# A change to a kernel

A Trainium2 kernel in Tile. Each change is traced through the code before it is run; then its result is given, and at the end why.

## The inputs

From the reference program:

~~~python
D_MODEL = 2048
BATCH = 1
SEQ = 512
DEPTH = 1
GRID_W = 64
CTX_LEN = 256
FOURIER_GROUPS = 4
FOURIER_GROUP_W = 128
FOURIER_W = FOURIER_GROUPS * FOURIER_GROUP_W
MLA_HEADS = 8
Q_RANK = 512
KV_RANK = 256
QK_NOPE = 128
QK_ROPE = 64
QK_HEAD = QK_NOPE + QK_ROPE
V_HEAD = 128
ROPE_THETA = 10000.0
AXIS_PAIRS = QK_ROPE // 4
Q_BLOCK = 128
CONV_W = 512
CONV_K = 3
N_BRANCH = 3
D_FF = ((8 * D_MODEL // 3 + 255) // 256) * 256
N_MOD = 6
RMS_EPS = 1e-6
OFF_F = 0
OFF_CQ = OFF_F + FOURIER_W
OFF_CKV = OFF_CQ + Q_RANK
OFF_KR = OFF_CKV + KV_RANK
OFF_CX = OFF_KR + QK_ROPE
OFF_CB = OFF_CX + CONV_W
OFF_CC = OFF_CB + CONV_W
OFF_G = OFF_CC + CONV_W
N_IN = OFF_G + N_BRANCH * D_MODEL
kernel_name = "hybrid_fourier_mla_shortconv_dit"
_first_inputs = setup_inputs
_narrow_inputs = setup_inputs
~~~

The reference program's inputs, by name, type and shape:

~~~text
x: float32 [1, 512, 2048]
c: float32 [1, 2048]
ctx: float32 [1, 256, 2048]
c_ctx: float32 [2048]
w_ada: float32 [1, 2048, 12288]
b_ada: float32 [1, 12288]
norm_mix: float32 [1, 2048]
norm_ffn: float32 [1, 2048]
w_in: float32 [1, 2048, 9024]
b_gate: float32 [1, 6144]
q_a_norm: float32 [1, 512]
kv_a_norm: float32 [1, 256]
w_uq: float32 [1, 512, 1536]
w_ukv: float32 [1, 256, 2048]
q_norm: float32 [1, 192]
k_norm: float32 [1, 192]
w_f_out: float32 [1, 512, 2048]
w_mla_out: float32 [1, 1024, 2048]
conv_w: float32 [1, 3, 512]
w_conv_out: float32 [1, 512, 2048]
w_out: float32 [1, 2048, 2048]
w_ffn_gate: float32 [1, 2048, 5632]
w_ffn_up: float32 [1, 2048, 5632]
w_ffn_down: float32 [1, 5632, 2048]
~~~

## The kernel

This version passes the check below.

~~~python
import math
from contextlib import ExitStack
import concourse.bass as bass
import concourse.tile as tile
from concourse import mybir
from concourse.masks import make_identity
from concourse._compat import with_exitstack
F32 = mybir.dt.float32
F32R = mybir.dt.float32r
BF16 = mybir.dt.bfloat16
AF = mybir.ActivationFunctionType
ALU = mybir.AluOpType
AX = mybir.AxisListType
PS = bass.MemoryType.PSUM
DR = bass.MemoryType.DRAM
P = 128
T = 512
D = 2048
KT = D // P
NCTX = 256
DFF = 5632
H = 8
NOPE = 128
ROPE = 64
KEYS = T + NCTX
OFF_CQ, OFF_CKV, OFF_CX, OFF_CB, OFF_CC, OFF_G = 512, 1024, 1344, 1856, 2368, 2880
EPS = 1e-6
@with_exitstack
def hybrid_block(ctx: ExitStack, tc: tile.TileContext, I, out):
    nc = tc.nc
    mul, add, sub = ALU.mult, ALU.add, ALU.subtract
    w_ada, w_in = I["w_ada"][0], I["w_in"][0]
    w_uq, w_ukv = I["w_uq"][0], I["w_ukv"][0]
    const = ctx.enter_context(tc.tile_pool(name="const", bufs=1))
    tmp = ctx.enter_context(tc.tile_pool(name="tmp", bufs=3))
    small = ctx.enter_context(tc.tile_pool(name="small", bufs=2))
    ypool = ctx.enter_context(tc.tile_pool(name="ypool", bufs=8))
    dram = ctx.enter_context(tc.tile_pool(name="dram", bufs=1, space=DR))
    def t2(name="t2"):
        return tmp.tile([P, 512], F32, tag="t2", name=name)
    def yt(name, dt):
        return ypool.tile([P, 2, 512], dt, tag="yt", name=name)
    def tk(t):
        return slice(t * P, (t + 1) * P)
    def split_load(src, a, n):
        raw = stage.tile([P, a, n], F32, tag="raw", name="raw")
        nc.sync.dma_start(raw, src)
        hi = stage.tile([P, a, n], F32R, tag="whi", name="whi")
        lo = stage.tile([P, a, n], F32R, tag="wlo", name="wlo")
        nc.scalar.copy(hi, raw)
        nc.vector.tensor_tensor(lo, raw, hi.bitcast(F32), op=sub)
        return hi, lo
    def wblk(w, k0, nk, c0, n):
        return split_load(w[k0 * P:(k0 + nk) * P, c0:c0 + n].rearrange("(k p) n -> p k n", p=P), nk, n)
    def mm3(ps, a, b, start, stop):
        nc.tensor.matmul(ps, a[0], b[0], start=start, stop=False)
        nc.tensor.matmul(ps, a[1], b[0], start=False, stop=False)
        nc.tensor.matmul(ps, a[0], b[1], start=False, stop=stop)
    def split_to(hi, lo, src):
        nc.scalar.copy(hi, src)
        nc.vector.tensor_tensor(lo, src, hi.bitcast(F32), op=sub)
    ident = const.tile([P, P], F32, name="ident")
    make_identity(nc, ident)
    ones = const.tile([P, P], F32, name="ones")
    nc.vector.memset(ones, 1.0)
    sel = const.tile([P, 2, P], F32R, name="sel")
    nc.gpsimd.memset(sel.bitcast(F32), 0.0)
    for i in range(2):
        nc.scalar.copy(sel[:, i, i:i + 1], ones[:, :1])
    mhalf = const.tile([P, 8], F32, name="mhalf")
    nc.vector.memset(mhalf, -0.5)
    cols = const.tile([P, P], F32, name="cols")
    cols2 = const.tile([P, P], F32, name="cols2")
    C_C, C_CC, C_NM, C_NF, C_BG, C_QA, C_KVA, C_QN, C_KN = 0, 16, 32, 48, 64, 112, 116, 118, 119
    C2_BA, C2_CW = 0, 96
    def rsq(dst, v):
        nc.gpsimd.tensor_tensor(dst, v, mhalf[:, :v.shape[-1]], op=ALU.pow)
    silc = const.tile([P, 32], F32, name="silc")
    modc = const.tile([P, 4, 16], F32, name="modc")
    a2 = const.tile([P, 16], F32, name="a2")
    AL = const.tile([P, KT, 2], F32, name="AL")
    SH = const.tile([P, KT, 2], F32, name="SH")
    gqk = const.tile([P, 1], F32, name="gqk")
    st_q = const.tile([P, 4], F32, name="st_q")
    rcq = const.tile([P, 4], F32, name="rcq")
    rcq2 = const.tile([P, 4], F32, name="rcq2")
    st_kv = const.tile([P, 6], F32, name="st_kv")
    rkv = const.tile([P, 6], F32, name="rkv")
    rkv2 = const.tile([P, 6], F32, name="rkv2")
    krss = const.tile([P, 6], F32, name="krss")
    krot = const.tile([P, 6, ROPE], F32, name="krot")
    spx = [dram.tile([P, 2, 512], F32, name=f"spx{i}") for i in range(8)]
    spa = [dram.tile([P, 512], F32, name=f"spa{i}") for i in range(KT)]
    spg = [dram.tile([P, 512], F32, name=f"spg{i}") for i in range(KT)]
    actx = ExitStack()
    actp = actx.enter_context(tc.tile_pool(name="act1", bufs=16, reuse_waits="tile"))
    stage = actx.enter_context(tc.tile_pool(name="stage1", bufs=3, reuse_waits="tile"))
    sx = ExitStack()
    spool = sx.enter_context(tc.tile_pool(name="spool", bufs=6, reuse_waits="tile"))
    rx = ExitStack()
    rawpool = rx.enter_context(tc.tile_pool(name="rawpool", bufs=5, side="right", reuse_waits="tile"))
    psx = ExitStack()
    psp = psx.enter_context(tc.tile_pool(name="ps0", bufs=5, space=PS, reuse_waits="tile"))
    def bank(tag, name, bufs):
        return psp.tile([P, 512], F32, tag=tag, name=name, bufs=bufs)
    def act(name, dt):
        return actp.tile([P, 2, 512], dt, tag="act", name=name)
    order = ExitStack()
    order.enter_context(tc.manual_schedule(engines={mybir.EngineType.SP}))
    xs = small.tile([P, 4, 2], F32, name="xs", bufs=1)
    xT = [yt(f"xT{i}", F32) for i in range(8)]
    def load_tok(src, nt, half, ss, poolf):
        r = []
        for t in range(nt):
            x = poolf()
            nc.sync.dma_start(x, src[t * P:(t + 1) * P, half * 1024:(half + 1) * 1024])
            r.append(x)
        tok_stats(r, half, ss)
        return r
    def tok_stats(r, half, ss):
        for t, x in enumerate(r):
            junk = tmp.tile([P, 1024], BF16, tag="junk", name="junk", bufs=1)
            nc.scalar.activation(junk, x, AF.Square, accum_out=ss[:, t, half:half + 1])
    xr_ = [load_tok(I["x"][0], 4, 0, xs, lambda: spool.tile([P, 1024], F32, tag="s", name="xtok")),
           load_tok(I["x"][0], 4, 1, xs, lambda: actp.tile([P, 1024], F32, tag="act", name="xtok"))]
    rows = t2("rows")
    rows2 = t2("rows2")
    def load_rows(dst, r0, ap, n):
        (nc.scalar if dst is rows else nc.gpsimd).dma_start(dst[r0:r0 + n, :P], ap)
    load_rows(rows, C_C, I["c"].rearrange("o (k p) -> (o k) p", p=P), 16)
    load_rows(rows, C_CC, I["c_ctx"].rearrange("(k p) -> k p", p=P), 16)
    load_rows(rows, C_NM, I["norm_mix"].rearrange("o (k p) -> (o k) p", p=P), 16)
    load_rows(rows, C_NF, I["norm_ffn"].rearrange("o (k p) -> (o k) p", p=P), 16)
    load_rows(rows, C_BG, I["b_gate"].rearrange("o (k p) -> (o k) p", p=P), 48)
    load_rows(rows, C_QA, I["q_a_norm"].rearrange("o (k p) -> (o k) p", p=P), 4)
    load_rows(rows, C_KVA, I["kv_a_norm"].rearrange("o (k p) -> (o k) p", p=P), 2)
    load_rows(rows, C_QN, I["q_norm"][:, :NOPE], 1)
    load_rows(rows, C_KN, I["k_norm"][:, :NOPE], 1)
    load_rows(rows2, C2_BA, I["b_ada"].rearrange("o (k p) -> (o k) p", p=P), 96)
    load_rows(rows2, C2_CW, I["conv_w"][0].rearrange("w (k p) -> (w k) p", p=P), 12)
    def x_tr(half):
        r = xr_[half]
        for k in range(8):
            kt = half * 8 + k
            pt = bank("tp", "ptx", 2)
            for t in range(4):
                nc.tensor.transpose(pt[:, t * P:(t + 1) * P], r[t][:, k * P:(k + 1) * P], ident)
            if half == 0 or k % 2 == 0:
                nc.vector.tensor_copy(xT[kt // 2][:, kt % 2], pt)
            else:
                nc.scalar.copy(xT[kt // 2][:, kt % 2], pt)
    x_tr(0)
    pt = bank("tp", "pt", 2)
    nc.tensor.transpose(pt[:, :120], rows[:120, :P], ident[:120, :120])
    nc.vector.tensor_copy(cols[:, :120], pt[:, :120])
    pt = bank("tp", "pt", 2)
    nc.tensor.transpose(pt[:, :108], rows2[:108, :P], ident[:108, :108])
    nc.vector.tensor_copy(cols2[:, :108], pt[:, :108])
    nc.scalar.activation(silc, cols[:, :32], AF.Silu)
    nc.vector.tensor_tensor(gqk, cols[:, C_QN:C_QN + 1], cols[:, C_KN:C_KN + 1], op=mul)
    cst = [actp.tile([P, 8, P], F32R, tag="act", name=f"cst{i}") for i in range(2)]
    for i in range(2):
        nc.gpsimd.memset(cst[i].bitcast(F32), 0.0)
        for l in range(2):
            s = silc[:, 16 * l + 8 * i:16 * l + 8 * i + 8]
            nc.scalar.copy(cst[i][:, :, 2 * l], s)
            nc.vector.tensor_tensor(cst[i][:, :, 2 * l + 1], s, cst[i][:, :, 2 * l].bitcast(F32), op=sub)
    x_tr(1)
    def bcast_rows(dst, rs, n):
        pt = bank("tp", "ptb", 2)
        for t in range(n):
            dg = small.tile([P, P], F32, tag="dg", name="dg", bufs=2)
            nc.vector.tensor_scalar(dg, ident, rs[:, t:t + 1], None, op0=mul)
            nc.tensor.matmul(pt[:, t * P:(t + 1) * P], ones, dg, start=True, stop=True)
        nc.vector.tensor_copy(dst, pt[:, :n * P])
    def row_rstd(ss, n, width):
        ms = small.tile([P, 8], F32, tag="ms", name="ms")
        nc.vector.tensor_tensor(ms[:, :n], ss[:, :, 0], ss[:, :, 1], op=add)
        nc.vector.tensor_scalar(ms[:, :n], ms[:, :n], 1.0 / width, EPS, op0=mul, op1=add)
        rs = small.tile([P, 8], F32, tag="rs", name="rs")
        rsq(rs[:, :n], ms[:, :n])
        return rs
    rbc = spool.tile([P, 512], F32, tag="rbc", name="rbc", bufs=1)
    bcast_rows(rbc, row_rstd(xs, 4, D), 4)
    hh = [None] * 8
    hl = [None] * 8
    hch = [None] * 4
    hcl = [None] * 4
    rbc_c = spool.tile([P, NCTX], F32, tag="rbcc", name="rbc_c", bufs=1)
    POOL_UNITS = (0, 2, 4)
    fps = [bank("ps", f"fps{t}", 5) for t in range(4)]
    fq = []
    def f_step(n=1):
        for _ in range(n):
            if fq:
                c, j, t, fw = fq.pop(0)
                mm3(fps[t], (hh[c][:, j, tk(t)], hl[c][:, j, tk(t)]), fw,
                    c == 0 and j == 0, c == 7 and j == 1)
    for c in range(8):
        gv = bank("gv", "gv", 1) if c % 2 else bank("ps", "gv", 5)
        late = []
        for k2 in range(8):
            if k2 % 2:
                raw = stage.tile([P, 2, 2, 256], F32, tag="raw", name="raws")
            else:
                raw = rawpool.tile([P, 2, 2, 256], F32, tag="raws", name="raws", bufs=4)
            for s in range(2):
                nc.sync.dma_start(raw[:, :, s], w_ada[k2 * 256:(k2 + 1) * 256, s * D + c * 256:s * D + (c + 1) * 256]
                                  .rearrange("(k p) n -> p k n", p=P))
            rf = raw.rearrange("p k s n -> p k (s n)")
            hi = stage.tile([P, 2, 512], F32R, tag="whi", name="whi")
            lo = stage.tile([P, 2, 512], F32R, tag="wlo", name="wlo")
            nc.scalar.copy(hi, rf)
            eng = nc.gpsimd if k2 in POOL_UNITS else nc.vector
            eng.tensor_tensor(lo, rf, hi.bitcast(F32), op=sub)
            for j in range(2):
                kt = 2 * k2 + j
                nc.tensor.matmul(gv, cst[kt // 8][:, kt % 8], hi[:, j], start=kt == 0, stop=False)
            late.append((k2, lo))
            f_step()
            if len(late) > 1 or k2 == 7:
                for u, lo in late:
                    for j in range(2):
                        kt = 2 * u + j
                        nc.tensor.matmul(gv, cst[kt // 8][:, kt % 8], lo[:, j], start=False, stop=kt == KT - 1)
                late = []
        g4 = t2("g4")
        nc.vector.tensor_copy(g4[:4], gv[:4])
        pt = bank("tp", "ptg", 2)
        for j in range(4):
            nc.tensor.transpose(pt[:, 4 * j:4 * j + 4], g4[:4, j * P:(j + 1) * P], ident[:4, :4])
        gs = small.tile([P, 4, 2, 2], F32, tag="gs", name="gs")
        nc.vector.tensor_copy(gs.rearrange("p a b c -> p (a b c)"), pt[:, :16])
        g2 = small.tile([P, 4, 2], F32, tag="g2", name="g2")
        nc.vector.tensor_tensor(g2, gs[:, :, :, 0], gs[:, :, :, 1], op=add)
        for l in range(2):
            nc.vector.tensor_tensor(SH[:, 2 * c:2 * c + 2, l], g2[:, 0:2, l],
                                    cols2[:, C2_BA + 2 * c:C2_BA + 2 * c + 2], op=add)
            nc.vector.tensor_tensor(g2[:, 2:4, l], g2[:, 2:4, l],
                                    cols2[:, C2_BA + 16 + 2 * c:C2_BA + 16 + 2 * c + 2], op=add)
            nc.vector.scalar_tensor_tensor(AL[:, 2 * c:2 * c + 2, l], g2[:, 2:4, l], 1.0,
                                           cols[:, C_NM + 2 * c:C_NM + 2 * c + 2], op0=add, op1=mul)
        hh[c] = act(f"hh{c}", F32R)
        hl[c] = act(f"hl{c}", F32R)
        for j in range(2):
            kt = 2 * c + j
            u = t2("u")
            nc.vector.scalar_tensor_tensor(u, xT[c][:, j], AL[:, kt, 0:1], rbc, op0=mul, op1=mul)
            nc.scalar.activation(hh[c][:, j], u, AF.Identity, bias=SH[:, kt, 0:1])
            nc.vector.scalar_tensor_tensor(hl[c][:, j], u, SH[:, kt, 0:1], hh[c][:, j].bitcast(F32), op0=add, op1=sub)
        rawf = stage.tile([P, 2, 512], F32, tag="raw", name="rawf")
        nc.sync.dma_start(rawf, w_in[2 * c * P:2 * (c + 1) * P, 0:512].rearrange("(k p) n -> p k n", p=P))
        for j in range(2):
            fhi = rawpool.tile([P, 512], F32R, tag="fhi", name="fhi", bufs=3)
            flo = rawpool.tile([P, 512], F32R, tag="flo", name="flo", bufs=3)
            split_to(fhi, flo, rawf[:, j])
            fq += [(c, j, t, (fhi, flo)) for t in range(4)]
    f_step(8)
    Fh = [spool.tile([P, 2, 512], F32R, tag="s", name=f"Fh{i}") for i in range(2)]
    Fl = [spool.tile([P, 2, 512], F32R, tag="s", name=f"Fl{i}") for i in range(2)]
    for t in range(4):
        split_to(Fh[t // 2][:, t % 2], Fl[t // 2][:, t % 2], fps[t])
    def hk(kt, sl=slice(None)):
        return hh[kt // 2][:, kt % 2, sl], hl[kt // 2][:, kt % 2, sl]
    mod_steps = []
    mod_acc = [None]
    def mod_step(b, kt):
        raw = stage.tile([P, 1024], F32, tag="raw", name="raw")
        nc.sync.dma_start(raw, w_ada[kt * P:(kt + 1) * P, 2 * D + b * 1024:2 * D + (b + 1) * 1024])
        if kt == 0:
            mod_acc[0] = apool.tile([P, 1024], F32, tag="macc", name="macc", bufs=1)
            nc.vector.tensor_scalar(mod_acc[0], raw, silc[:, 0:1], None, op0=mul)
        else:
            nc.vector.scalar_tensor_tensor(mod_acc[0], raw, silc[:, kt:kt + 1], mod_acc[0], op0=mul, op1=add)
        if kt == KT - 1:
            acc = mod_acc[0]
            pt = bank("tp", "ptm", 2)
            hi = stage.tile([P, 2, 512], F32R, tag="whi", name="mhi")
            lo = stage.tile([P, 2, 512], F32R, tag="wlo", name="mlo")
            split_to(hi, lo, acc.rearrange("p (a n) -> p a n", a=2))
            for i in range(2):
                nc.tensor.matmul(pt, sel[:, i], hi[:, i], start=i == 0, stop=False)
                nc.tensor.matmul(pt, sel[:, i], lo[:, i], start=False, stop=i == 1)
            r2 = t2("r2")
            nc.vector.tensor_copy(r2[:2], pt[:2])
            pc = bank("tp", "ptn", 2)
            for j in range(4):
                nc.tensor.transpose(pc[:, 2 * j:2 * j + 2], r2[:2, tk(j)], ident[:2, :2])
            m, k0 = b // 2, (b % 2) * 8
            nc.vector.tensor_tensor(modc[:, m, k0:k0 + 8].rearrange("p (i j) -> p j i", i=2),
                                    pc[:, :8].rearrange("p (j i) -> p j i", i=2),
                                    cols2[:, C2_BA + 32 + b * 8:C2_BA + 40 + b * 8].rearrange("p (i j) -> p j i", i=2), op=add)
    for b in range(8):
        for kt in range(KT):
            mod_steps.append((b, kt))
    def mods(n=1):
        for _ in range(n):
            if mod_steps:
                mod_step(*mod_steps.pop(0))
    rx.close()
    cqx = ExitStack()
    cqp = cqx.enter_context(tc.tile_pool(name="cqp", bufs=4, side="right", reuse_waits="tile"))
    cqr = [spool.tile([P, 2, 512], F32, tag="s", name=f"cqr{i}") for i in range(2)]
    ctok = [[None, None], [None, None]]
    cqps = [bank("ps", f"cqp{t}", 5) for t in range(4)]
    for k2 in range(8):
        w = wblk(w_in, 2 * k2, 2, OFF_CQ, 512)
        nc.sync.dma_start(spx[k2], xT[k2])
        if 2 <= k2 < 6:
            i, t = (k2 - 2) // 2, k2 % 2
            ctok[i][t] = ypool.tile([P, 1024], F32, tag="yt", name="ctok")
            nc.sync.dma_start(ctok[i][t], I["ctx"][0][tk(t), i * 1024:(i + 1) * 1024])
        for j in range(2):
            kt = 2 * k2 + j
            for t in range(4):
                mm3(cqps[t], hk(kt, tk(t)), (w[0][:, j], w[1][:, j]), kt == 0, kt == KT - 1)
    for t in range(4):
        junk = tmp.tile([P, 1024], BF16, tag="junk", name="junk", bufs=1)
        nc.scalar.activation(junk[:, :512], cqps[t], AF.Square, accum_out=st_q[:, t:t + 1])
        nc.vector.tensor_copy(cqr[t // 2][:, t % 2], cqps[t])
    nc.vector.tensor_scalar(st_q, st_q, 1.0 / 512, EPS, op0=mul, op1=add)
    rsq(rcq, st_q)
    nc.vector.scalar_tensor_tensor(rcq2, rcq, 1.0 / 192, rcq, op0=mul, op1=mul)
    cqT = [[cqp.tile([P, 512], F32R, tag="cq3", name=f"cqT{j}{s}", bufs=8) for s in range(2)] for j in range(4)]
    for j in range(4):
        g = cols[:, C_QA + j:C_QA + j + 1]
        pt = bank("tp", "ptq", 2)
        for t in range(4):
            nc.tensor.transpose(pt[:, tk(t)], cqr[t // 2][:, t % 2, j * P:(j + 1) * P], ident)
        nc.scalar.activation(cqT[j][0], pt, AF.Copy, scale=g)
        nc.vector.scalar_tensor_tensor(cqT[j][1], pt, g, cqT[j][0].bitcast(F32), op0=mul, op1=sub)
    order.close()
    cs = small.tile([P, 2, 2], F32, name="cs", bufs=1)
    for half in range(2):
        tok_stats(ctok[half], half, cs)
    bcast_rows(rbc_c, row_rstd(cs, 2, D), 2)
    for q in range(4):
        hch[q] = ypool.tile([P, 4, NCTX], F32R, tag="yt", name=f"hch{q}")
        hcl[q] = ypool.tile([P, 4, NCTX], F32R, tag="yt", name=f"hcl{q}")
        for j2 in range(2):
            pt = bank("tp", "ptc", 2)
            for j in range(2):
                for t in range(2):
                    k = (4 * q + 2 * j2 + j) % 8
                    nc.tensor.transpose(pt[:, j * 256 + t * P:j * 256 + (t + 1) * P], ctok[q // 2][t][:, tk(k)], ident)
            for j in range(2):
                kt = 4 * q + 2 * j2 + j
                hj = hch[q][:, 2 * j2 + j]
                u = t2("uc")
                nc.vector.scalar_tensor_tensor(u[:, :NCTX], pt[:, j * 256:j * 256 + 256], AL[:, kt, 1:2], rbc_c, op0=mul, op1=mul)
                nc.scalar.activation(hj, u[:, :NCTX], AF.Identity, bias=SH[:, kt, 1:2])
                nc.vector.scalar_tensor_tensor(hcl[q][:, 2 * j2 + j], u[:, :NCTX], SH[:, kt, 1:2], hj.bitcast(F32),
                                               op0=add, op1=sub)
    kvp = [bank("ps", f"kvp{t}", 5) for t in range(5)] + [bank("gv", "kvp5", 1)]
    for k2 in range(8):
        w = wblk(w_in, 2 * k2, 2, OFF_CKV, 320)
        for j in range(2):
            kt = 2 * k2 + j
            ww = (w[0][:, j], w[1][:, j])
            for t in range(6):
                lhs = hk(kt, tk(t)) if t < 4 else (hch[kt // 4][:, kt % 4, tk(t - 4)], hcl[kt // 4][:, kt % 4, tk(t - 4)])
                mm3(kvp[t][:, :320], lhs, ww, kt == 0, kt == KT - 1)
    kvr = [spool.tile([P, 3, 320], F32, tag="s", name=f"kvr{i}") for i in range(2)]
    for t in range(6):
        junk = tmp.tile([P, 1024], BF16, tag="junk", name="junk", bufs=1)
        nc.scalar.activation(junk[:, :256], kvp[t][:, :256], AF.Square, accum_out=st_kv[:, t:t + 1])
        nc.scalar.activation(junk[:, :64], kvp[t][:, 256:320], AF.Square, accum_out=krss[:, t:t + 1])
        nc.vector.tensor_copy(kvr[t // 3][:, t % 3], kvp[t][:, :320])
    psx.close()
    psx = ExitStack()
    psp = psx.enter_context(tc.tile_pool(name="ps1", bufs=6, space=PS, reuse_waits="tile"))
    gx = ExitStack()
    gpool = gx.enter_context(tc.tile_pool(name="gpool", bufs=8, side="right", reuse_waits="tile"))
    nc.vector.tensor_scalar(st_kv, st_kv, 1.0 / 256, EPS, op0=mul, op1=add)
    rsq(rkv, st_kv)
    nc.vector.scalar_tensor_tensor(rkv2, rkv, 1.0 / 192, rkv, op0=mul, op1=mul)
    nc.vector.tensor_scalar(krss, krss, 1.0 / 192, EPS, op0=mul, op1=add)
    def rope_tables(pool, gain, name):
        cs = t2("rcs")[:, :256].rearrange("p (t s f) -> p t s f", t=4, s=2)
        nc.sync.dma_start(cs, I["rope"].rearrange("(t p) (s f) -> p t s f", p=P, s=2))
        gb = const.tile([P, ROPE], F32, name="gb" + name)
        nc.sync.dma_start(gb, gain[0, NOPE:].partition_broadcast(P))
        C = pool.tile([P, 4, ROPE], F32, tag="C" + name, name="C" + name, bufs=1)
        S = pool.tile([P, 4, ROPE], F32, tag="S" + name, name="S" + name, bufs=1)
        g1 = gb[:, 0:32].unsqueeze(1).broadcast_to([P, 4, 32])
        g2 = gb[:, 32:64].unsqueeze(1).broadcast_to([P, 4, 32])
        nc.vector.tensor_tensor(C[:, :, :32], cs[:, :, 0], g1, op=mul)
        nc.vector.tensor_tensor(C[:, :, 32:], cs[:, :, 0], g2, op=mul)
        nc.vector.scalar_tensor_tensor(S[:, :, :32], cs[:, :, 1], -1.0, g2, op0=mul, op1=mul)
        nc.vector.tensor_tensor(S[:, :, 32:], cs[:, :, 1], g1, op=mul)
        return C, S, gb
    Ck, Sk, gk = rope_tables(gpool, I["k_norm"], "k")
    for t in range(6):
        kr = kvr[t // 3][:, t % 3, 256:320]
        if t < 4:
            a = small.tile([P, 2, ROPE], F32, tag="ra", name="ra")
            b = small.tile([P, 2, ROPE], F32, tag="rb", name="rb")
            nc.vector.tensor_tensor(a[:, 0], kr, Ck[:, t], op=mul)
            nc.vector.tensor_tensor(b[:, 0, :32], kr[:, 32:], Sk[:, t, :32], op=mul)
            nc.vector.tensor_tensor(b[:, 0, 32:], kr[:, :32], Sk[:, t, 32:], op=mul)
            nc.vector.tensor_tensor(krot[:, t], a[:, 0], b[:, 0], op=add)
        else:
            nc.vector.tensor_tensor(krot[:, t], kr, gk, op=mul)
    ckvT = [[cqp.tile([P, KEYS], F32R, tag="cq2", name=f"ckvT{j}{s}", bufs=4) for s in range(2)] for j in range(2)]
    for j in range(2):
        g = cols[:, C_KVA + j:C_KVA + j + 1]
        for (t0, nt) in ((0, 4), (4, 2)):
            pt = bank("tp", "ptk", 2)
            for t in range(t0, t0 + nt):
                nc.tensor.transpose(pt[:, tk(t - t0)], kvr[t // 3][:, t % 3, j * P:(j + 1) * P], ident)
            dst = slice(t0 * P, (t0 + nt) * P)
            nc.scalar.activation(ckvT[j][0][:, dst], pt[:, :nt * P], AF.Copy, scale=g)
            nc.vector.scalar_tensor_tensor(ckvT[j][1][:, dst], pt[:, :nt * P], g, ckvT[j][0][:, dst].bitcast(F32),
                                           op0=mul, op1=sub)
    TH = T // 2 + 2
    G = [ypool.tile([P, 2, 2, TH], F32R, tag="yt", name=f"G{g}") for g in range(4)]
    for tr in range(2):
        gp = [bank("ps", f"gp{g}", 6) for g in range(4)]
        for u in range(2):
            w = split_load(I["dft_t"][tr, u * 256:(u + 1) * 256].rearrange("(k p) n -> p k n", p=P), 2, TH)
            for j in range(2):
                t = 2 * u + j
                for g in range(4):
                    gsl = tk(g)
                    mm3(gp[g][:, :TH], (Fh[u][:, j, gsl], Fl[u][:, j, gsl]), (w[0][:, j], w[1][:, j]), t == 0, t == 3)
        for g in range(4):
            split_to(G[g][:, 0, tr], G[g][:, 1, tr], gp[g][:, :TH])
    dc = split_load(I["dft_c"].rearrange("s p n -> p s n"), 2, P)
    fTh = [yt(f"fTh{i}", F32R) for i in range(2)]
    fTl = [yt(f"fTl{i}", F32R) for i in range(2)]
    for g in range(4):
        pa = bank("ps", "pa", 6)
        pb = bank("ps", "pb", 6)
        mm3(pa[:, :TH], (dc[0][:, 0], dc[1][:, 0]), (G[g][:, 0, 0], G[g][:, 1, 0]), True, True)
        mm3(pb[:, :TH], (dc[0][:, 1], dc[1][:, 1]), (G[g][:, 0, 1], G[g][:, 1, 1]), True, True)
        sa = t2("sa")
        f = t2("f")
        nc.scalar.copy(sa[:, :257], pa[:, :257])
        nc.vector.tensor_tensor(f[:, :257], sa[:, :257], pb[:, :257], op=sub)
        nc.vector.tensor_tensor(f[:, 257:512], sa[:, 255:0:-1], pb[:, 255:0:-1], op=add)
        split_to(fTh[g // 2][:, g % 2], fTl[g // 2][:, g % 2], f)
    gx.close()
    sx.close()
    ax = ExitStack()
    apool = ax.enter_context(tc.tile_pool(name="apool", bufs=2, side="right", reuse_waits="tile"))
    def proj_pair(w, c0, nkt, rhs, name, side=0):
        pp = [bank("ps", name, 6) for _ in range(2)]
        for k0 in range(0, nkt, 4):
            ww = wblk(w, k0, 4, c0, 256)
            mods(side)
            for k in range(4):
                kt = k0 + k
                for n in range(2):
                    mm3(pp[n], (ww[0][:, k, tk(n)], ww[1][:, k, tk(n)]), rhs(kt), kt == 0, kt == nkt - 1)
        return pp
    vTh = [yt(f"vTh{i}", F32R) for i in range(2)]
    vTl = [yt(f"vTl{i}", F32R) for i in range(2)]
    for i in range(2):
        cc = proj_pair(w_in, OFF_CC + 256 * i, KT, hk, "pcc", 1)
        cx = proj_pair(w_in, OFF_CX + 256 * i, KT, hk, "pcx", 1)
        ys = []
        for n in range(2):
            ct = 2 * i + n
            wv = [cols2[:, C2_CW + 4 * k + ct:C2_CW + 4 * k + ct + 1] for k in range(3)]
            uu = apool.tile([P, 512], F32, tag="cu", name="cu", bufs=2)
            yy = apool.tile([P, 512], F32, tag="cy", name="cy", bufs=2)
            nc.scalar.copy(uu, cc[n])
            nc.vector.tensor_tensor(uu, uu, cx[n], op=mul)
            nc.scalar.activation(yy, uu, AF.Copy, scale=wv[1])
            nc.vector.scalar_tensor_tensor(yy[:, 1:], uu[:, :511], wv[0], yy[:, 1:], op0=mul, op1=add)
            nc.vector.scalar_tensor_tensor(yy[:, :511], uu[:, 1:], wv[2], yy[:, :511], op0=mul, op1=add)
            ys.append(yy)
        cb = proj_pair(w_in, OFF_CB + 256 * i, KT, hk, "pcb", 1)
        for n in range(2):
            nc.vector.tensor_tensor(ys[n], ys[n], cb[n], op=mul)
            split_to(vTh[i][:, n], vTl[i][:, n], ys[n])
    def fk(kt):
        return fTh[kt // 2][:, kt % 2], fTl[kt // 2][:, kt % 2]
    def vk(kt):
        return vTh[kt // 2][:, kt % 2], vTl[kt // 2][:, kt % 2]
    def gate(b, j, n, pp):
        s = apool.tile([P, 512], F32, tag="sg", name="sg", bufs=4)
        nc.scalar.activation(s, pp, AF.Sigmoid, bias=cols[:, C_BG + b * 16 + 2 * j + n:C_BG + b * 16 + 2 * j + n + 1])
        return s
    for j in range(8):
        c0 = 256 * j
        g0 = proj_pair(w_in, OFF_G + c0, KT, hk, "pg0", 1)
        s0 = [gate(0, j, n, g0[n]) for n in range(2)]
        yf = proj_pair(I["w_f_out"][0], c0, 4, fk, "pyf", 1)
        for n in range(2):
            nc.vector.tensor_tensor(s0[n], s0[n], yf[n], op=mul)
        g2_ = proj_pair(w_in, OFF_G + 2 * D + c0, KT, hk, "pg2", 1)
        s2 = [gate(2, j, n, g2_[n]) for n in range(2)]
        yc = proj_pair(I["w_conv_out"][0], c0, 4, vk, "pyc")
        for n in range(2):
            nc.vector.tensor_tensor(s2[n], s2[n], yc[n], op=mul)
            nc.gpsimd.tensor_tensor(s0[n], s0[n], s2[n], op=add)
            nc.sync.dma_start(spa[2 * j + n], s0[n])
        g1 = proj_pair(w_in, OFF_G + D + c0, KT, hk, "pg1", 1)
        for n in range(2):
            s1 = gate(1, j, n, g1[n])
            nc.sync.dma_start(spg[2 * j + n], s1)
    mods(200)
    ax.close()
    actx.close()
    psx.close()
    bx = ExitStack()
    bpool = bx.enter_context(tc.tile_pool(name="bpool", bufs=4, reuse_waits="tile"))
    stage = bx.enter_context(tc.tile_pool(name="stageb", bufs=2, reuse_waits="tile"))
    rpool = bx.enter_context(tc.tile_pool(name="rpool", bufs=2, side="right", reuse_waits="tile"))
    psx = ExitStack()
    psp = psx.enter_context(tc.tile_pool(name="ps2", bufs=2, space=PS, reuse_waits="tile"))
    Cq, Sq, _ = rope_tables(rpool, I["q_norm"], "q")
    heads = {}
    def prep(hp):
        kT = [bpool.tile([P, 3, KEYS], F32R, tag="kT", name=f"kT{s}") for s in range(2)]
        vv = [[bpool.tile([P, 3, 2, P], F32R, tag="vh", name=f"vh{u}"),
               ypool.tile([P, 3, 2, P], F32R, tag="yt", name=f"vl{u}")] for u in range(2)]
        qT = [bpool.tile([P, 3, 512], F32R, tag="qT", name=f"qT{s}") for s in range(2)]
        sq = small.tile([P, 4, 2], F32, tag="sq", name="sq")
        qsc = small.tile([P, 4, 2], F32, tag="qsc", name="qsc")
        heads[hp] = (qT, kT, vv, qsc, yt(f"at{hp}", F32))
        W = {}
        def kv_mm(t):
            if t == 0:
                W["kv"] = wblk(w_ukv, 0, 2, hp * 512, 512)
            kvw = W["kv"]
            ps = bank("mm", "kvps", 2)
            for kt in range(2):
                mm3(ps, (ckvT[kt][0][:, tk(t)], ckvT[kt][1][:, tk(t)]), (kvw[0][:, kt], kvw[1][:, kt]), kt == 0, kt == 1)
            p3 = ps.rearrange("p (h s d) -> p h s d", h=2, s=2)
            ss = small.tile([P, 2], F32, tag="kss", name="kss")
            junk = tmp.tile([P, 1024], BF16, tag="junk", name="junk", bufs=1)
            for h in range(2):
                nc.scalar.activation(junk[:, :P], p3[:, h, 0], AF.Square, accum_out=ss[:, h:h + 1])
            nc.vector.tensor_scalar(ss, ss, rkv2[:, t:t + 1], krss[:, t:t + 1], op0=mul, op1=add)
            rk = small.tile([P, 2], F32, tag="rk", name="rk")
            rsq(rk, ss)
            vh, vl = vv[t // 3][0][:, t % 3], vv[t // 3][1][:, t % 3]
            nc.scalar.activation(vh, p3[:, :, 1], AF.Copy, scale=rkv[:, t:t + 1])
            nc.vector.scalar_tensor_tensor(vl, p3[:, :, 1], rkv[:, t:t + 1], vh.bitcast(F32), op0=mul, op1=sub)
            kn = small.tile([P, 2], F32, tag="kn", name="kn")
            nc.vector.tensor_scalar(kn, rk, rkv[:, t:t + 1], None, op0=mul)
            ks = t2("ks")
            for h in range(2):
                nc.scalar.activation(ks[:, tk(h)], p3[:, h, 0], AF.Copy, scale=kn[:, h:h + 1])
                nc.vector.tensor_scalar(ks[:, 256 + 64 * h:320 + 64 * h], krot[:, t], rk[:, h:h + 1], None, op0=mul)
            return ks
        def kv_tr(t, ks):
            pt = bank("tp", "ptk", 2)
            for i in range(3):
                nc.tensor.transpose(pt[:, tk(i)], ks[:, tk(i)], ident)
            pn = pt[:, :256].rearrange("p (a b) -> p a b", a=2)
            kh, kl = kT[0][:, :2, tk(t)], kT[1][:, :2, tk(t)]
            nc.scalar.activation(kh, pn, AF.Copy, scale=gqk)
            nc.vector.scalar_tensor_tensor(kl, pn, gqk, kh.bitcast(F32), op0=mul, op1=sub)
            split_to(kT[0][:, 2, tk(t)], kT[1][:, 2, tk(t)], pt[:, 256:384])
        def q_mm(t):
            if t == 0:
                W["q"] = [wblk(w_uq, 2 * i, 2, hp * 384, 384) for i in range(2)]
            ps = bank("mm", "qps", 2)
            for kt in range(4):
                w = W["q"][kt // 2]
                mm3(ps[:, :384], (cqT[kt][0][:, tk(t)], cqT[kt][1][:, tk(t)]), (w[0][:, kt % 2], w[1][:, kt % 2]), kt == 0, kt == 3)
            p3 = ps[:, :384].rearrange("p (h d) -> p h d", h=2)
            junk = tmp.tile([P, 1024], BF16, tag="junk", name="junk", bufs=1)
            for h in range(2):
                nc.scalar.activation(junk[:, :192], p3[:, h], AF.Square, accum_out=sq[:, t, h:h + 1])
            qs = t2("qs")
            nc.scalar.copy(qs[:, :256].rearrange("p (h d) -> p h d", h=2), p3[:, :, :NOPE])
            ra = small.tile([P, 2, ROPE], F32, tag="ra", name="ra")
            rb = small.tile([P, 2, ROPE], F32, tag="rb", name="rb")
            x1, x2 = p3[:, :, 128:160], p3[:, :, 160:192]
            nc.vector.tensor_tensor(ra, p3[:, :, 128:192], Cq[:, t].unsqueeze(1).broadcast_to([P, 2, ROPE]), op=mul)
            nc.vector.tensor_tensor(rb[:, :, :32], x2, Sq[:, t, :32].unsqueeze(1).broadcast_to([P, 2, 32]), op=mul)
            nc.vector.tensor_tensor(rb[:, :, 32:], x1, Sq[:, t, 32:].unsqueeze(1).broadcast_to([P, 2, 32]), op=mul)
            nc.vector.tensor_tensor(qs[:, 256:384].rearrange("p (h d) -> p h d", h=2), ra, rb, op=add)
            return qs
        def q_tr(t, qs):
            pt = bank("tp", "ptq", 2)
            for i in range(3):
                nc.tensor.transpose(pt[:, tk(i)], qs[:, tk(i)], ident)
            split_to(qT[0][:, :, tk(t)], qT[1][:, :, tk(t)], pt[:, :384].rearrange("p (a b) -> p a b", a=3))
            if t == 3:
                for u in range(4):
                    nc.vector.tensor_scalar(sq[:, u], sq[:, u], rcq2[:, u:u + 1], EPS, op0=mul, op1=add)
                rsq(qsc.rearrange("p a b -> p (a b)"), sq.rearrange("p a b -> p (a b)"))
                for u in range(4):
                    nc.vector.tensor_scalar(qsc[:, u], qsc[:, u], rcq[:, u:u + 1], 192.0 ** -0.5, op0=mul, op1=mul)
        prev = None
        for mmf, trf, n in ((kv_mm, kv_tr, 6), (q_mm, q_tr, 4)):
            for t in range(n):
                r = mmf(t)
                if prev is not None:
                    prev[0](*prev[1:])
                prev = (trf, t, r)
                yield
        prev[0](*prev[1:])
        yield
    def scores(i):
        hp, h, qt = i // 8, i // 4 % 2, i % 4
        qT, kT, vv, qsc, at = heads[hp]
        sc = psp.tile([P, 2, 512], F32, tag="sc", name="sc", bufs=2)
        r = slice(64 * h, 64 * h + 64)
        for half in range(2):
            ksl = slice(384 * half, 384 * half + 384)
            o = sc[:, half, :384]
            mm3(o, (qT[0][:, h, tk(qt)], qT[1][:, h, tk(qt)]), (kT[0][:, h, ksl], kT[1][:, h, ksl]), True, False)
            mm3(o, (qT[0][r, 2, tk(qt)], qT[1][r, 2, tk(qt)]), (kT[0][r, 2, ksl], kT[1][r, 2, ksl]), False, True)
        s3 = sc[:, :, :384]
        mx = small.tile([P, 1], F32, tag="mx", name="mx")
        nc.vector.reduce_max(mx, s3, axis=AX.XY)
        nb = small.tile([P, 1], F32, tag="nb", name="nb")
        nc.vector.tensor_scalar(nb, mx, qsc[:, qt, h:h + 1], -1.0, op0=mul, op1=mul)
        pr = rpool.tile([P, 2, 384], F32, tag="pr", name="pr")
        sm = small.tile([P, 1], F32, tag="sm", name="sm")
        nc.scalar.activation(pr, s3, AF.Exp, bias=nb, scale=qsc[:, qt, h:h + 1], accum_out=sm)
        ri = small.tile([P, 1], F32, tag="ri", name="ri")
        nc.vector.reciprocal(ri, sm)
        nc.vector.tensor_scalar(pr, pr, ri, None, op0=mul)
        return pr
    def transp(i, pr, PT):
        for half in range(2):
            pt = bank("tp", "ptp", 2)
            for b in range(3):
                nc.tensor.transpose(pt[:, tk(b)], pr[:, half, tk(b)], ident)
            p3t = pt[:, :384].rearrange("p (a b) -> p a b", a=3)
            split_to(PT[half][0][:, :, tk(i % 2)], PT[half][1][:, :, tk(i % 2)], p3t)
    def weigh(i, PT):
        hp, h, qp = i // 8, i // 4 % 2, i % 4 // 2
        vv, at = heads[hp][2], heads[hp][4]
        av = bank("mm", "avps", 2)
        for kt in range(6):
            v = vv[kt // 3]
            mm3(av[:, :256], (v[0][:, kt % 3, h], v[1][:, kt % 3, h]), (PT[kt // 3][0][:, kt % 3], PT[kt // 3][1][:, kt % 3]),
                kt == 0, kt == 5)
        nc.scalar.copy(at[:, h, 256 * qp:256 * qp + 256], av[:, :256])
    if True:
        for _ in prep(0):
            pass
        NI = 4 * H
        nxt = iter(())
        PTs = {}
        prs = {0: scores(0)}
        for i in range(NI):
            if i % 8 == 0 and i // 8 + 1 < H // 2:
                nxt = prep(i // 8 + 1)
            if i % 2 == 0:
                PTs[i // 2] = [[rpool.tile([P, 3, 256], F32R, tag=f"PT{s}", name=f"PT{s}", bufs=3) for s in range(2)]
                               for _ in range(2)]
            if i + 1 < NI:
                prs[i + 1] = scores(i + 1)
            if i % 2 == 0 and i > 0:
                weigh(i - 1, PTs.pop(i // 2 - 1))
            next(nxt, None)
            transp(i, prs.pop(i), PTs[i // 2])
            if i % 8 in (0, 1, 3, 5):
                next(nxt, None)
        weigh(NI - 1, PTs.pop(NI // 2 - 1))
    psx.close()
    bx.close()
    cqx.close()
    act2x = ExitStack()
    actp = act2x.enter_context(tc.tile_pool(name="act2", bufs=16, reuse_waits="tile"))
    stage = act2x.enter_context(tc.tile_pool(name="stage2", bufs=3, reuse_waits="tile"))
    ex = ExitStack()
    ep = ex.enter_context(tc.tile_pool(name="ep1", bufs=2, side="right", reuse_waits="tile"))
    psx = ExitStack()
    psp = psx.enter_context(tc.tile_pool(name="ps3", bufs=6, space=PS, reuse_waits="tile"))
    ath, atl = [], []
    for hp in range(H // 2):
        ath.append(ep.tile([P, 2, 512], F32R, tag="ath", name=f"ath{hp}", bufs=4))
        atl.append(ep.tile([P, 2, 512], F32R, tag="atl", name=f"atl{hp}", bufs=4))
        for h in range(2):
            split_to(ath[hp][:, h], atl[hp][:, h], heads[hp][4][:, h])
    def ak(kt):
        return ath[kt // 2][:, kt % 2], atl[kt // 2][:, kt % 2]
    mh, ml = [], []
    for j in range(8):
        mh.append(act(f"mh{j}", F32R))
        ml.append(act(f"ml{j}", F32R))
        ld = []
        for n in range(2):
            g = ep.tile([P, 512], F32, tag="lg", name="lg", bufs=4)
            a = ep.tile([P, 512], F32, tag="la", name="la", bufs=4)
            nc.sync.dma_start(g, spg[2 * j + n])
            nc.sync.dma_start(a, spa[2 * j + n])
            ld.append((g, a))
        ym = proj_pair(I["w_mla_out"][0], 256 * j, 8, ak, "pym")
        for n in range(2):
            g, a = ld[n]
            nc.vector.tensor_tensor(g, g, ym[n], op=mul)
            nc.gpsimd.tensor_tensor(a, a, g, op=add)
            split_to(mh[j][:, n], ml[j][:, n], a)
    def mk(kt):
        return mh[kt // 2][:, kt % 2], ml[kt // 2][:, kt % 2]
    ex.close()
    ex = ExitStack()
    ep = ex.enter_context(tc.tile_pool(name="ep2", bufs=2, side="right", reuse_waits="tile"))
    xn = [None] * 8
    xa = [None] * 8
    sqa = ep.tile([P, 512], F32, tag="sqa", name="sqa", bufs=1)
    nc.vector.scalar_tensor_tensor(a2, modc[:, 2], 1.0, cols[:, C_NF:C_NF + 16], op0=add, op1=mul)
    pms = bank("tp", "pms", 2)
    def sumsq(s, start, stop):
        for t in range(4):
            nc.tensor.matmul(pms[:, t:t + 1], s[:, tk(t)], ones[:, :1], start=start and t == 0, stop=stop and t == 3)
    for j in range(8):
        xr = ep.tile([P, 2, 512], F32, tag="xr", name="xr", bufs=2)
        nc.sync.dma_start(xr, spx[j])
        po = proj_pair(I["w_out"][0], 256 * j, KT, mk, "pwo")
        xn[j] = yt(f"xn{j}", F32)
        xa[j] = ep.tile([P, 2, 512], F32, tag="xa", name=f"xa{j}", bufs=8)
        if j == 7:
            sumsq(sqa, True, False)
        for n in range(2):
            kt = 2 * j + n
            nc.vector.scalar_tensor_tensor(xn[j][:, n], po[n], modc[:, 0, kt:kt + 1], xr[:, n], op0=mul, op1=add)
            if kt == 0:
                nc.scalar.activation(sqa, xn[j][:, n], AF.Square)
            else:
                s = t2("sq2")
                nc.scalar.activation(s, xn[j][:, n], AF.Square)
                if j < 7:
                    nc.gpsimd.tensor_tensor(sqa, sqa, s, op=add)
                else:
                    sumsq(s, False, n == 1)
        for n in range(2):
            nc.scalar.activation(xa[j][:, n], xn[j][:, n], AF.Copy, scale=a2[:, 2 * j + n:2 * j + n + 1])
    ms = small.tile([P, 8], F32, tag="ms", name="ms")
    nc.vector.tensor_scalar(ms[:, :4], pms[:, :4], 1.0 / D, EPS, op0=mul, op1=add)
    rs = small.tile([P, 8], F32, tag="rs", name="rs")
    rsq(rs[:, :4], ms[:, :4])
    rb2 = bank("tp", "ptb", 2)
    for t in range(4):
        dg = ep.tile([P, P], F32, tag="dg2", name="dg2", bufs=4)
        nc.vector.tensor_scalar(dg, ident, rs[:, t:t + 1], None, op0=mul)
        nc.tensor.matmul(rb2[:, tk(t)], ones, dg, start=True, stop=True)
    h2h, h2l = [], []
    for c in range(8):
        h2h.append(act(f"h2h{c}", F32R))
        h2l.append(act(f"h2l{c}", F32R))
        for j in range(2):
            kt = 2 * c + j
            u = t2("u2")
            nc.vector.tensor_tensor(u, xa[c][:, j], rb2, op=mul)
            nc.scalar.activation(h2h[c][:, j], u, AF.Identity, bias=modc[:, 1, kt:kt + 1])
            nc.vector.scalar_tensor_tensor(h2l[c][:, j], u, modc[:, 1, kt:kt + 1], h2h[c][:, j].bitcast(F32), op0=add, op1=sub)
    def h2k(kt):
        return h2h[kt // 2][:, kt % 2], h2l[kt // 2][:, kt % 2]
    ex.close()
    ep = act2x.enter_context(tc.tile_pool(name="ep3", bufs=2, side="right", reuse_waits="tile"))
    def gate_up(c):
        r = []
        for i in range(2):
            n0 = c * 512 + i * 256
            pg = proj_pair(I["w_ffn_gate"][0], n0, KT, h2k, "pfg")
            sg = []
            for n in range(2):
                s = ep.tile([P, 512], F32, tag="sg", name="sgf", bufs=4)
                nc.scalar.activation(s, pg[n], AF.Silu)
                sg.append(s)
            pu = proj_pair(I["w_ffn_up"][0], n0, KT, h2k, "pfu")
            for n in range(2):
                nc.vector.tensor_tensor(sg[n], sg[n], pu[n], op=mul)
                ah = ep.tile([P, 512], F32R, tag="fah", name="fah", bufs=8)
                al = ep.tile([P, 512], F32R, tag="fal", name="fal", bufs=8)
                split_to(ah, al, sg[n])
                r.append((ah, al))
        return r
    def down(c, a, last):
        for j in range(8):
            pp = [bank("ps", "pfd", 6) for _ in range(2)]
            ww = wblk(I["w_ffn_down"][0], 4 * c, 4, 256 * j, 256)
            for k in range(4):
                for n in range(2):
                    mm3(pp[n], (ww[0][:, k, tk(n)], ww[1][:, k, tk(n)]), a[k], k == 0, k == 3)
            for n in range(2):
                kt = 2 * j + n
                nc.vector.scalar_tensor_tensor(xn[j][:, n], pp[n], modc[:, 3, kt:kt + 1], xn[j][:, n], op0=mul, op1=add)
            if last:
                ot = ep.tile([P, 4, 256], F32, tag="ot", name="ot", bufs=2)
                for t2_ in range(2):
                    pt = bank("tp", "pto", 2)
                    for q in range(2):
                        for n in range(2):
                            nc.tensor.transpose(pt[:, q * 256 + n * P:q * 256 + (n + 1) * P],
                                                xn[j][:, n, tk(2 * t2_ + q)], ident)
                    dst = ot[:, 2 * t2_:2 * t2_ + 2].rearrange("p a b -> p (a b)")
                    if t2_ == 0:
                        nc.vector.tensor_copy(dst, pt)
                    else:
                        nc.scalar.copy(dst, pt)
                nc.sync.dma_start(out[:, 256 * j:256 * j + 256].rearrange("(t p) d -> p t d", p=P), ot)
    NCH = DFF // 512
    prev = gate_up(0)
    for c in range(1, NCH):
        cur = gate_up(c)
        down(c - 1, prev, False)
        prev = cur
    down(NCH - 1, prev, True)
    psx.close()
    act2x.close()
_INS = ["x", "c", "ctx", "c_ctx", "w_ada", "b_ada", "norm_mix", "norm_ffn", "w_in", "b_gate", "q_a_norm", "kv_a_norm",
        "w_uq", "w_ukv", "q_norm", "k_norm", "w_f_out", "w_mla_out", "conv_w", "w_conv_out", "w_out",
        "w_ffn_gate", "w_ffn_up", "w_ffn_down"]
def _tables():
    import numpy as np
    t = np.arange(T)
    inv = (np.float32(10000.0) ** (-np.arange(16, dtype=np.float32) / np.float32(16))).astype(np.float32)
    ang = np.concatenate([(t // 64)[:, None].astype(np.float32) * inv, (t % 64)[:, None].astype(np.float32) * inv], axis=1)
    rope = np.concatenate([np.cos(ang), np.sin(ang)], axis=1).astype(np.float32)
    a = 2 * np.pi * ((t[:, None] * np.arange(T // 2 + 2)[None]) % T) / T
    dft_t = np.stack([np.cos(a), np.sin(a)]).astype(np.float32)
    n = np.arange(P)
    b = 2 * np.pi * ((n[:, None] * n[None]) % P) / P
    dft_c = (np.stack([np.cos(b), np.sin(b)]) / math.sqrt(T * P)).astype(np.float32)
    return {"rope": rope, "dft_t": dft_t, "dft_c": dft_c}
def kernel(**inputs):
    import numpy as _np
    import concourse.bacc as _bacc
    import concourse.tile as _tile
    from concourse import mybir as _mybir
    from concourse.bass_utils import run_bass_kernel_spmd as _run
    nc = _bacc.Bacc("TRN2", target_bir_lowering=False, num_devices=1)
    arrays, aps = {}, {}
    given = {n: inputs[n] for n in _INS}
    given.update(_tables())
    for name, v in given.items():
        a = _np.ascontiguousarray(v)
        arrays[f"in_{name}_dram"] = a
        aps[name] = nc.dram_tensor(f"in_{name}_dram", a.shape, _mybir.dt.from_np(a.dtype), kind="ExternalInput").ap()
    o = nc.dram_tensor("out_0_dram", (T, D), _mybir.dt.from_np(_np.dtype("float32")), kind="ExternalOutput").ap()
    with _tile.TileContext(nc, schedule_with_timeline_sim=True) as tc:
        hybrid_block(tc, aps, o)
    r = _run(nc, [arrays], core_ids=[0])
    return r.results[0]["out_0_dram"].reshape(1, T, D)
~~~

## The check

Each version is built for the chip and then run in the instruction-level simulator with its race detector on. The run must end, and the outputs must be finite and agree with the reference within bounds. A version can fail by a data race, a semaphore race, a deadlock, NaN or inf, wrong values, a read of memory that it has not written, or a refusal by the build. The simulator fills memory that was never written with NaN and refuses most reads of bytes that still belong to an earlier tile. Tile gives a tile its slot at its first write; tiles of one tag take their slots in the order in which the code first writes them, while other ready work may be reordered; a deadlock over slots is found when the kernel is built. The race detector takes semaphore waits and drains, with what follows from them, as order. Queue order serves between TensorE's matmuls and transposes, except in the row-tile case below; on another engine it does not order a compute instruction's write after an earlier compute instruction's read, whatever the distance. It also counts as data races, when nothing orders them, two engines on one PSUM bank and 32-partition quadrant, reads included; two matmuls from different row tiles of one tiling mode into one bank and quadrant; and two Pool instructions in which different Q7 cores both read or both write the same 16 partitions, the cores being counted from each operand's start partition. A wait on an engine's compute instruction covers its earlier compute instructions. Most reads of SBUF or PSUM bytes last written under another tensor's name are refused, padding included.

## Change 1, to the kernel above

~~~diff
--- before.py
+++ after.py
@@ -63,10 +63,6 @@
     make_identity(nc, ident)
     ones = const.tile([P, P], F32, name="ones")
     nc.vector.memset(ones, 1.0)
-    sel = const.tile([P, 2, P], F32R, name="sel")
-    nc.gpsimd.memset(sel.bitcast(F32), 0.0)
-    for i in range(2):
-        nc.scalar.copy(sel[:, i, i:i + 1], ones[:, :1])
     mhalf = const.tile([P, 8], F32, name="mhalf")
     nc.vector.memset(mhalf, -0.5)
     cols = const.tile([P, P], F32, name="cols")
@@ -441,8 +437,13 @@
         split_to(fTh[g // 2][:, g % 2], fTl[g // 2][:, g % 2], f)
     gx.close()
     sx.close()
+    kv0p = cqx.enter_context(tc.tile_pool(name="kv0p", bufs=2, side="right", reuse_waits="tile"))
     ax = ExitStack()
     apool = ax.enter_context(tc.tile_pool(name="apool", bufs=2, side="right", reuse_waits="tile"))
+    sel = apool.tile([P, 2, P], F32R, tag="sel", bufs=1, name="sel")
+    nc.gpsimd.memset(sel.bitcast(F32), 0.0)
+    for i in range(2):
+        nc.scalar.copy(sel[:, i, i:i + 1], ones[:, :1])
     def proj_pair(w, c0, nkt, rhs, name, side=0):
         pp = [bank("ps", name, 6) for _ in range(2)]
         for k0 in range(0, nkt, 4):
@@ -501,6 +502,10 @@
             s1 = gate(1, j, n, g1[n])
             nc.sync.dma_start(spg[2 * j + n], s1)
     mods(200)
+    raw = stage.tile([P, 2, 512], F32, tag="raw", name="raw")
+    nc.sync.dma_start(raw, w_ukv[:, :512].rearrange("(k p) n -> p k n", p=P))
+    kv0 = [kv0p.tile([P, 2, 512], F32R, tag="kv0", name=f"kv0{s}", bufs=2) for s in range(2)]
+    split_to(kv0[0], kv0[1], raw)
     ax.close()
     actx.close()
     psx.close()
@@ -511,19 +516,20 @@
     psx = ExitStack()
     psp = psx.enter_context(tc.tile_pool(name="ps2", bufs=2, space=PS, reuse_waits="tile"))
     Cq, Sq, _ = rope_tables(rpool, I["q_norm"], "q")
-    heads = {}
+    heads, attn = {}, []
     def prep(hp):
         kT = [bpool.tile([P, 3, KEYS], F32R, tag="kT", name=f"kT{s}") for s in range(2)]
         vv = [[bpool.tile([P, 3, 2, P], F32R, tag="vh", name=f"vh{u}"),
-               ypool.tile([P, 3, 2, P], F32R, tag="yt", name=f"vl{u}")] for u in range(2)]
+               kv0p.tile([P, 3, 2, P], F32R, tag="kv0", name=f"vl{u}", bufs=2) if hp == H // 2 - 1
+               else ypool.tile([P, 3, 2, P], F32R, tag="yt", name=f"vl{u}")] for u in range(2)]
         qT = [bpool.tile([P, 3, 512], F32R, tag="qT", name=f"qT{s}") for s in range(2)]
         sq = small.tile([P, 4, 2], F32, tag="sq", name="sq")
         qsc = small.tile([P, 4, 2], F32, tag="qsc", name="qsc")
-        heads[hp] = (qT, kT, vv, qsc, yt(f"at{hp}", F32))
+        heads[hp] = (qT, kT, vv, qsc)
         W = {}
         def kv_mm(t):
             if t == 0:
-                W["kv"] = wblk(w_ukv, 0, 2, hp * 512, 512)
+                W["kv"] = kv0 if hp == 0 else wblk(w_ukv, 0, 2, hp * 512, 512)
             kvw = W["kv"]
             ps = bank("mm", "kvps", 2)
             for kt in range(2):
@@ -599,7 +605,7 @@
         yield
     def scores(i):
         hp, h, qt = i // 8, i // 4 % 2, i % 4
-        qT, kT, vv, qsc, at = heads[hp]
+        qT, kT, vv, qsc = heads[hp]
         sc = psp.tile([P, 2, 512], F32, tag="sc", name="sc", bufs=2)
         r = slice(64 * h, 64 * h + 64)
         for half in range(2):
@@ -628,13 +634,16 @@
             split_to(PT[half][0][:, :, tk(i % 2)], PT[half][1][:, :, tk(i % 2)], p3t)
     def weigh(i, PT):
         hp, h, qp = i // 8, i // 4 % 2, i % 4 // 2
-        vv, at = heads[hp][2], heads[hp][4]
+        vv = heads[hp][2]
+        if hp == len(attn):
+            attn.append((yt(f"ath{hp}", F32R), yt(f"atl{hp}", F32R)))
         av = bank("mm", "avps", 2)
         for kt in range(6):
             v = vv[kt // 3]
             mm3(av[:, :256], (v[0][:, kt % 3, h], v[1][:, kt % 3, h]), (PT[kt // 3][0][:, kt % 3], PT[kt // 3][1][:, kt % 3]),
                 kt == 0, kt == 5)
-        nc.scalar.copy(at[:, h, 256 * qp:256 * qp + 256], av[:, :256])
+        o = slice(256 * qp, 256 * qp + 256)
+        split_to(attn[hp][0][:, h, o], attn[hp][1][:, h, o], av[:, :256])
     if True:
         for _ in prep(0):
             pass
@@ -648,13 +657,13 @@
             if i % 2 == 0:
                 PTs[i // 2] = [[rpool.tile([P, 3, 256], F32R, tag=f"PT{s}", name=f"PT{s}", bufs=3) for s in range(2)]
                                for _ in range(2)]
+            next(nxt, None)
             if i + 1 < NI:
                 prs[i + 1] = scores(i + 1)
             if i % 2 == 0 and i > 0:
                 weigh(i - 1, PTs.pop(i // 2 - 1))
-            next(nxt, None)
             transp(i, prs.pop(i), PTs[i // 2])
-            if i % 8 in (0, 1, 3, 5):
+            if i % 8 in (1,4,7):
                 next(nxt, None)
         weigh(NI - 1, PTs.pop(NI // 2 - 1))
     psx.close()
@@ -667,14 +676,8 @@
     ep = ex.enter_context(tc.tile_pool(name="ep1", bufs=2, side="right", reuse_waits="tile"))
     psx = ExitStack()
     psp = psx.enter_context(tc.tile_pool(name="ps3", bufs=6, space=PS, reuse_waits="tile"))
-    ath, atl = [], []
-    for hp in range(H // 2):
-        ath.append(ep.tile([P, 2, 512], F32R, tag="ath", name=f"ath{hp}", bufs=4))
-        atl.append(ep.tile([P, 2, 512], F32R, tag="atl", name=f"atl{hp}", bufs=4))
-        for h in range(2):
-            split_to(ath[hp][:, h], atl[hp][:, h], heads[hp][4][:, h])
     def ak(kt):
-        return ath[kt // 2][:, kt % 2], atl[kt // 2][:, kt % 2]
+        return attn[kt // 2][0][:, kt % 2], attn[kt // 2][1][:, kt % 2]
     mh, ml = [], []
     for j in range(8):
         mh.append(act(f"mh{j}", F32R))
~~~

### Trace

1. The hunks in diff order.
- `sel` (F32R, 1024 B per partition) leaves `const`.
- A new pool `kv0p` opens on the right side under `cqx`, tag `kv0`, 2 slots. `sel` is rebuilt in `apool`, with its memset and two copies.
- After `mods(200)`, a `raw` load of `w_ukv[:, :512]` is split into `kv0[0]` and `kv0[1]`.
- `heads` loses `at`. The `vl` tiles of the last `hp` move to tag `kv0`, and `kv_mm(0)` of `hp` 0 takes `kv0`.
- `scores` unpacks four values. `weigh` makes `ath`/`atl` in `ypool` tag `yt` and splits PSUM `av` into them.
- In the loop, `next(nxt, None)` moves ahead of `scores(i + 1)`, and the extra-step set goes from (0, 1, 3, 5) to (1, 4, 7).
- The `ep1` split of `at` goes; `ak` reads `attn`.

2. Does every user of `sel` come after its new writes? `mod_step` uses `sel[:, i]`. It is reached only through `mods`, called in `proj_pair` and as `mods(200)`, and both come after `apool` opens and before `ax.close()`. The memset covers all bytes through the F32 view, and the copies then set column i of row i from `ones`. Same tile name, written before read: this closes.

3. Is the pool nesting legal? Right side: `cqp`, then `gpool` (closed at `gx.close()`), then `kv0p`, then `apool` (closed at `ax.close()`), then `rpool` (closed at `bx.close()`). `cqx.close()` then pops `kv0p` and `cqp`. The order is last in, first out.

4. Space in bytes per partition. `const` without `sel` is about 5088, `tmp` 8192, `small` about 4032, `ypool` 32768: together 50080.
- Gate phase: 50080 + `act1` 65536 + `stage1` 36864 + `cqp` 28672 + `kv0p` 8192 + `apool` 21504 (`sel` 1024, `macc` 4096, `cu` 4096, `cy` 4096, `sg` 8192) = 210848.
- Attention phase: 50080 + `bpool` 73728 + `stageb` 24576 + `cqp` 28672 + `kv0p` 8192 + `rpool` 26624 = 211872.
- The Trainium skill's SBUF page leaves about 208 KiB, 212992 bytes. The kernel before the change, with `spool` and `gpool` both open, needed 51104 + 65536 + 36864 + 27648 + 28672 + 2048 = 211872. Both phases fit.

5. `kv0` slots: `kv0[0]` and `kv0[1]` fill both. Their readers are `kv_mm(0..5)` of `hp` 0, all in the `for _ in prep(0)` run. The `vl` tiles of `hp` 3 are first written during i = 16..23, long after. Each `vl` is filled for `t % 3` = 0..2 and both heads before `weigh` reads it. This closes.

6. `yt` slots, 8 in all. First writes run: `vl` of `hp` 0 (2), `vl` of `hp` 1 (2, in i = 0..7), `attn[0]` (2, from `weigh(1)` at i = 2). `vl1` of `hp` 1 is first written at `kv_mm(3)`, at the fourth step. Occupancy reaches 6. The `vl` tiles of `hp` 2 make 8. `attn[1]` starts at `weigh(9)`, i = 10, after `weigh(7)` at i = 8 has read `vl` of `hp` 0 for the last time. `attn[2]` starts at i = 18, after `weigh(15)` at i = 16. `attn[3]` starts at i = 26, after `weigh(23)` at i = 24. Then the eight `xn` tiles replace slots whose `ak` readers finish in the earlier projection. No cycle over slots.

7. Is `attn` fully written? `weigh` runs for i = 1, 3, 5, 7 of each `hp`, giving (h, qp) = (0,0), (0,1), (1,0), (1,1). All four quarters are written in both the high and low tiles. The split reads `av` from PSUM on the Scalar engine, then on the Vector engine with one PSUM input and the SBUF `hi`. The Trainium skill's PSUM page allows one PSUM tensor input. The second read follows the first through `hi`, so the two engines do not overlap on the bank.

8. How many steps does `prep` need? Its loop covers `kv_mm` for t = 0..5 and `q_mm` for t = 0..3, one `yield` each: steps 1..10. Each step runs the transposing function of the step before. Step 10 runs `q_mm(3)` and `q_tr(2)`. After the loop, `prev[0](*prev[1:])` runs `q_tr(3)`: step 11. Only `q_tr` with `t == 3` contains `rsq(qsc...)`, the first write of `qsc`.

9. Are 11 steps done before `scores(8)`, the first use of `hp` 1? In the new loop `scores(i + 1)` at i = 7 is `scores(8)`, with `next` ahead of it.
- i = 0: step 1.
- i = 1: step 2, then extra step 3.
- i = 2: step 4.
- i = 3: step 5.
- i = 4: step 6, then extra step 7.
- i = 5: step 8.
- i = 6: step 9.
- i = 7: step 10, then `scores(8)`, `transp(7)`, and extra step 11.
So `scores(8)` is traced after 10 steps, with step 11 still to come.

10. Check against the old loop, which passes. There `scores` came before `next`, with extras at 0, 1, 3, 5. The counts before `scores(8)` are 2, 4, 5, 7, 8, 10, 11 after i = 0..6. So 11 steps were done, matching step 8.

11. What does `scores(8)` read? `hp` = 1, `h` = 0, `qt` = 0. `qT[..][:, 0, tk(0)]` was written by `q_tr(0)` at step 8, and `kT` by `kv_tr(5)` at step 7, so the matmuls are fed. But `nc.vector.tensor_scalar(nb, mx, qsc[:, qt, h:h + 1], -1.0, ...)` and the Exp activation with `scale=qsc[:, qt, h:h + 1]` read `qsc` of `hp` 1. Its only writers are in `q_tr(3)`, traced later.

12. Could dependency tracking repair this? Edges follow the order in which the code is traced, so the later write is a write after a read and is placed behind it. The tile `qsc` of `hp` 1 has no earlier write under its name. The tag has 2 slots: one holds `qsc` of `hp` 0, and the other has not been written at all. The same miss repeats at `scores(16)` and `scores(24)`, where the slot's bytes would belong to an earlier head pair.

13. Does the prologue hide it? `prep(0)` is run to exhaustion, so `scores(0)..scores(7)` are right. The first bad read is at i = 7, on every schedule.

14. Weighing: pools, slots, space and the new attention tiles close in steps 2 to 7. The certain fault is the read of `qsc` for `hp` 1 ahead of its first write, from ten steps instead of eleven before `scores(8)`. It should show as a read of unwritten memory; NaN spreading from it would only be a later symptom. The forecast is failure by an unwritten read.

Verdict before the run: it reads memory that it has not written, or goes out of bounds (chance of passing: 3 in 100).

### Result

The version read memory that it had not written, or went out of bounds.

~~~text
RuntimeError: Attempt to read data for sbuf tensor qsc_8008 (id: 1224) accessed memory that's uninitialized
~~~

## Trying a fix

Steps 9 and 11 found this: `qsc_8008` is an instance of the tile `qsc`, read by `scores(8)` one `prep` step early. The repair must bring all three extra steps before i = 7; moving the last from 7 to 6 keeps the new loop order.

~~~diff
--- before.py
+++ after.py
@@ -664,5 +664,5 @@
                 weigh(i - 1, PTs.pop(i // 2 - 1))
             transp(i, prs.pop(i), PTs[i // 2])
-            if i % 8 in (1,4,7):
+            if i % 8 in (1, 4, 6):
                 next(nxt, None)
         weigh(NI - 1, PTs.pop(NI // 2 - 1))
~~~

Steps completed by the end of i = 0..6 become 1, 3, 4, 5, 7, 8, 10; the leading `next` at i = 7 runs step 11 before `scores(8)`, and likewise for later pairs. No tile or byte is added. At i = 8, `vh` of `hp` 2 still waits for `weigh(7)`, traced after it, but the second `mm` slot lets that proceed, and this order already built. A hidden later fault is the remaining risk. Chance of passing: 90 in 100.

The patched version passed the check.

The run confirms that step 11 ahead of `scores(8)` suffices in the simulator; the patched version was not run on a chip. The patch cures the fault and keeps the change's loop order. It gives up the extra step after `transp(7)`, so `q_tr(3)` comes earlier. "The repair must bring all three extra steps before i = 7" is too strong: a second `next` ahead of `scores(8)` at i = 7 would also serve.

## Why change 1 failed

In straight code such as this, the bytes that a read takes must be written by code traced before that read; a write traced later cannot feed an earlier read. For `qsc` that puts the eleventh call, which resumes `prep` after its loop and runs `q_tr(3)`, ahead of each later pair's first `scores`. The original kernel's extras at (0, 1, 3, 5) protected these lines.

A chip would be harmed (not run): by the code's order, the first query block of the first head in each later pair would be scaled by whatever the slot held.

The trace in hindsight. The forecast was right. Step 9 decided it, on the count in step 8, and step 11 names the unwritten `qsc`. One figure is false: step 4 counts `ypool` as 32768 bytes, but the slots of a tag are as large as its largest tile, and `G` (`[P, 2, 2, TH]`, `TH` = 258) takes 4128 bytes, so `ypool` takes 33024. The sums become 211104 for the gate phase, 212128 for attention and 212128 for the kernel before, all still under 212992, so the step's conclusion stands. Step 2 is also wrong to place every `mods` call before `ax.close()`: the later `proj_pair` calls leave `side` at 0, so they call `mods(0)`, which runs no `mod_step`; no use of `sel` follows the close, and the step's conclusion stands. The old totals of step 10 hold. Step 12's statement that edges follow traced order leaned on the builder; the uninitialized read agrees with it. Its misses at `scores(16)` and `scores(24)` were not reached. The patched version, which keeps the other edits, settles the doubts of steps 2 to 7 on pools, space and the `attn` tiles as far as this check goes.

To carry over. When a change moves `next` calls of a generator around their consumer, count the calls completed before the first use of each new batch, including the final one that runs after the generator's loop, and compare with the step that writes the last-produced tile.
